# A change to a kernel

A Trainium2 kernel in Tile. Each change is traced through the code before it is run; then its result is given, and at the end why.

## The inputs

From the reference program:

~~~python
D_MODEL = 1024
BATCH = 1
SEQ = 1024
DEPTH = 1
CTX_LEN = 256
GRID_W = 64
D_CONV = 1024
CONV_W = 3
N_HEADS = 8
DK = 64
DV = 128
D_MLSTM = N_HEADS * DV
D_FF = 4 * D_MODEL
CHUNK = 128
N_DIR = 2
N_BRANCH = 2
EPS = 1e-6
STATE_SPLITS = (N_HEADS * DK, D_MLSTM, N_DIR * N_HEADS, N_DIR * N_HEADS)
REST_SPLITS = (N_HEADS * DK, D_MLSTM, D_CONV, D_CONV, D_CONV, N_BRANCH * D_MODEL)
COL_SPLITS = STATE_SPLITS + REST_SPLITS
D_IN = sum(COL_SPLITS)
N_STATE_COLS = sum(STATE_SPLITS)
COL_OFFSETS = tuple(np.cumsum(COL_SPLITS)[:-1].tolist())
STATE_OFFSETS = tuple(np.cumsum(STATE_SPLITS)[:-1].tolist())
F_GATE_OFFSET = N_HEADS * DK + D_MLSTM + N_DIR * N_HEADS
kernel_name = "hybrid_conv_mlstm_prefix_dit"
_drawn_inputs = setup_inputs
def setup_inputs(seed: int = 0) -> dict:
    key = jax.random.key(seed)
    ks = jax.random.split(key, 20)
    def nrm(k, shape, s):
        return jax.random.normal(k, shape, jnp.float32) * s
    b_in = nrm(ks[7], (DEPTH, D_IN), 0.02)
    b_in = b_in.at[:, F_GATE_OFFSET:F_GATE_OFFSET + N_DIR * N_HEADS].add(
        jnp.tile(jnp.linspace(3.0, 6.0, N_HEADS), N_DIR))
    return {
        "x": nrm(ks[0], (BATCH, SEQ, D_MODEL), 1.0),
        "c": nrm(ks[1], (BATCH, D_MODEL), 1.0),
        "ctx": nrm(ks[2], (BATCH, CTX_LEN, D_MODEL), 1.0),
        "c_ctx": nrm(ks[3], (D_MODEL,), 1.0),
        "w_mod": nrm(ks[4], (DEPTH, D_MODEL, 6 * D_MODEL), 0.5 * D_MODEL ** -0.5),
        "b_mod": nrm(ks[5], (DEPTH, 6 * D_MODEL), 0.02),
        "norm1_w": 1.0 + nrm(ks[6], (DEPTH, D_MODEL), 0.02),
        "w_in": nrm(ks[8], (DEPTH, D_MODEL, D_IN), D_MODEL ** -0.5),
        "b_in": b_in,
        "conv_w": nrm(ks[9], (DEPTH, CONV_W, D_CONV), 0.5),
        "mlstm_norm_w": 1.0 + nrm(ks[10], (DEPTH, D_MLSTM), 0.02),
        "w_conv_out": nrm(ks[11], (DEPTH, D_CONV, D_MODEL), D_CONV ** -0.5),
        "w_mlstm_out": nrm(ks[12], (DEPTH, D_MLSTM, D_MODEL), D_MLSTM ** -0.5),
        "w_out": nrm(ks[13], (DEPTH, D_MODEL, D_MODEL), D_MODEL ** -0.5),
        "norm2_w": 1.0 + nrm(ks[14], (DEPTH, D_MODEL), 0.02),
        "w_ff1": nrm(ks[15], (DEPTH, D_MODEL, D_FF), D_MODEL ** -0.5),
        "w_ff2": nrm(ks[16], (DEPTH, D_FF, D_MODEL), D_FF ** -0.5),
        "final_norm_w": 1.0 + nrm(ks[17], (D_MODEL,), 0.02),
    }
def setup_inputs(seed=0):
    import zlib
    import numpy as np
    out = dict(_drawn_inputs(seed))
    spreads = {}
    factors = {'ctx': 24.792,
     'c_ctx': 27.344,
     'norm1_w': 6.798,
     'mlstm_norm_w': 64.0,
     'norm2_w': 48.784,
     'final_norm_w': 8.045,
     'w_mlstm_out': 3.082}
    for name, (base, spread) in spreads.items():
        noise = np.random.default_rng([zlib.crc32(name.encode()), seed]).standard_normal(out[name].shape)
        drawn = base * np.exp(spread * noise) if base else spread * noise
        out[name] = __import__('jax').numpy.asarray(drawn.astype(out[name].dtype))
    for name, factor in factors.items():
        out[name] = (out[name] * factor).astype(out[name].dtype)
    return out
~~~

## The kernel

This version passes the check below. Parts that the changes do not touch are left out, as marked.

~~~python
from contextlib import ExitStack
import concourse.bass as bass
import concourse.tile as tile
from concourse import mybir
from concourse._compat import with_exitstack
F32 = mybir.dt.float32
F32R = mybir.dt.float32r
AF = mybir.ActivationFunctionType
ALU = mybir.AluOpType
PSUM = bass.MemoryType.PSUM
P = 128
D = 1024
KT = 8
T = 1024
TT = 8
NCTX = 2
H = 8
NF = 32
EPS = 1e-6
NPG = 37
NPG2 = 4
PUMP = 1300.0
F32N = (1, 2, 3, 4, 5, 8)
LO_G = (1, 4, 5, 6, 9, 11, 12, 15)
ORDER = (
# ... lines 26 to 32 left out
MOD_RATE = 0.16
YC = 448
U_K, U_Q, U_O, U_X, U_GC, U_GB, U_MA, U_MB = 0, 4, 8, 16, 24, 32, 40, 48
NUNIT = 56
COLS = {}
# ... lines 38 to 41 left out
NCOL = _off
CST = {}
# ... lines 44 to 49 left out
NCST = _off
@with_exitstack
def tile_block(ctx: ExitStack, tc: tile.TileContext, x, cx, w_mod1, w_mod, w_v0, w_v, w_unit, w_conv, w_mls, w_o, w_f1, w_f2, cols_d, rows_d, cst_d, out):
# ... lines 53 to 55 left out
        def __init__(self, e):
            self.e = e
        def __getattr__(self, name):
            f = getattr(self.e, name)
            def call(*a, **kw):
                i = f(*a, **kw)
                if pinned[0]:
                    tc.keep_in_program_order(i)
                return i
            return call
    V, A, G, PE, SY = Engine(nc.vector), Engine(nc.scalar), Engine(nc.gpsimd), Engine(nc.tensor), nc.sync
    cpool = ctx.enter_context(tc.tile_pool(name="cpool", bufs=1))
    dpool = ctx.enter_context(tc.tile_pool(name="dpool", bufs=1, space=bass.MemoryType.DRAM))
    pg = ctx.enter_context(tc.tile_pool(name="pg", bufs=NPG))
    ws = ctx.enter_context(tc.tile_pool(name="ws", bufs=2))
    def store(dst, src):
        nc.gpsimd.dma_start(dst, src)
    def dma(dst, src, pin=True):
        i = SY.dma_start(dst, src)
        if pin:
            tc.keep_in_program_order(i)
    uid = [0]
    def nm(s):
        uid[0] += 1
        return f"{s}_{uid[0]}"
    def page(shape, dt=F32, name="pg"):
        return pg.tile(shape, dt, tag="pg", name=nm(name))
    def half(name):
        return ws.tile([P, 512], F32, tag="half", name=nm(name), bufs=4)
    cols = cpool.tile([P, NCOL], F32, name="cols")
    cst0 = cpool.tile([P, NCST0], F32, name="cst0")
    cst1 = page([P, NCST - NCST0], name="cst1")
    def col(name, i=0, n=1):
        o = COLS[name][0] + i
        return cols[:, o : o + n]
    def C(name):
        o, n = CST[name]
        if o < NCST0:
            return cst0[:, o : o + n]
        return cst1[:, o - NCST0 : o - NCST0 + n]
    ident, flip = C("ident"), C("flip")
    mask = C("mask").rearrange("p (d t) -> p d t", d=2)
    def split(src, hi, lo, eng_hi=None, eng_lo=None, pin=False):
        p, pinned[0] = pinned[0], pinned[0] or pin
        V.tensor_copy(hi, src) if eng_hi is V else A.activation(hi, src, AF.Copy)
        (eng_lo or G).tensor_tensor(lo, src, hi.bitcast(F32), op=ALU.subtract)
        pinned[0] = p
    def load_w_now(src, eng_lo=None, eng_hi=None):
        n = 1024
        st = ws.tile([P, n], F32, tag="wst", name=nm("wst"))
        dma(st, src, pin=False)
        hi = ws.tile([P, n], F32R, tag="whi", name=nm("whi"))
        lo = ws.tile([P, n], F32R, tag="wlo", name=nm("wlo"))
        split(st, hi, lo, eng_hi, eng_lo)
        return hi, lo
    stream, ready = [], []
    def fetch(n=1):
        while stream and len(ready) < n:
            ready.append(load_w_now(*stream.pop(0)))
    def take():
        fetch(1)
        w = ready.pop(0)
        fetch(1)
        return w
    pumps = []
    credit = [0.0]
    def pump_one():
        while pumps:
            try:
                next(pumps[0])
                return
            except StopIteration:
                pumps.pop(0)
    def pump(ns):
        credit[0] += ns
        while credit[0] >= PUMP:
            credit[0] -= PUMP
            pump_one()
    def keep(f):
        def call(*a, **kw):
            p, pinned[0] = pinned[0], True
            f(*a, **kw)
            pinned[0] = p
        return call
    def drain():
        while pumps:
            pump_one()
    dma(cols, cols_d)
    ps_es = ExitStack()
    wm = ps_es.enter_context(tc.tile_pool(name="wm", bufs=2))
    psg = ctx.enter_context(tc.tile_pool(name="psg", bufs=3, space=PSUM))
    psm = ps_es.enter_context(tc.tile_pool(name="psm", bufs=1, space=PSUM))
    psg2, turn = [], [0]
    def bank(tag="g"):
        if tag == "g":
            pool = psg
            if psg2:
                pool = (psg, psg2[0])[turn[0] % 8 > 2]
                turn[0] += 1
            return pool.tile([P, 512], F32, tag="g", name=nm("psg"))
        return psm.tile([P, 512], F32, tag=tag, name=nm("ps" + tag), bufs=2 if tag == "o" else 1)
    sig = cpool.tile([P, 16], F32, name="sig")
    A.activation(sig, col("c2", 0, 16), AF.Sigmoid)
    sil = cpool.tile([P, 8, 2], F32, name="sil")
    V.tensor_tensor(sil, col("c2", 0, 16).rearrange("p (v k) -> p k v", v=2), sig.rearrange("p (v k) -> p k v", v=2), op=ALU.mult)
    silr = cpool.tile([P, 8, 4], F32R, name="silr")
    V.tensor_copy(silr[:, :, 0:2], sil)
    V.tensor_tensor(silr[:, :, 2:4], sil, silr[:, :, 0:2].bitcast(F32), op=ALU.subtract)
    sil4 = cpool.tile([P, 8, 4], F32, name="sil4")
    V.memset(sil4, 0.0)
    V.tensor_copy(sil4[:, :, 0:2], sil)
    eps_c = cpool.tile([P, 1], F32, name="eps_c")
# ... lines 168 to 170 left out
    def wide(st, eng_hi=None, eng_lo=None):
        hi, lo = page([P, 1024], F32R, "whi"), page([P, 1024], F32R, "wlo")
        split(st, hi, lo, eng_hi, eng_lo, pin=True)
        return hi, lo
    def load_wide(src, **kw):
        st = page([P, 1024], name="wst")
        dma(st, src)
        return wide(st, **kw)
    def load_wide_s(src, **kw):
        st = ws.tile([P, 1024], F32, tag="wst", name=nm("wst"))
        dma(st, src)
        return wide(st, **kw)
    dma(cst0, cst_d[:, :NCST0])
    def rstd_of(xt, scratch):
        ss = ws.tile([P, 1], F32, tag="ss", name=nm("ss"))
        keep(A.activation)(scratch, xt, AF.Square, accum_out=ss)
        sd = ws.tile([P, 1], F32, tag="sd", name=nm("sd"))
        A.activation(sd, ss, AF.Sqrt, bias=eps_c, scale=1.0 / D)
        rs = ws.tile([P, 1], F32, tag="rs", name=nm("rs"))
        V.reciprocal(rs, sd)
        return rs
    def transposed(tiles, k):
        b = bank(("m0", "o", "m1", "o")[k % 4])
        for j, t in enumerate(tiles):
            PE.transpose(b[:, j * P : (j + 1) * P], xs[t][:, k * P : (k + 1) * P], ident)
        return b[:, : len(tiles) * P]
    comb = ws.tile([4, 2], F32, tag="comb", name="comb", bufs=1)
# ... lines 198 to 200 left out
    mod1 = cpool.tile([P, 2, 2, 8], F32, name="mod1")
    bmod1 = col("bmod", 0, 16).rearrange("p (s k) -> p s k", s=2)
    def mod_load(n):
        w = page([P, 1024], name="wmod")
        dma(w, w_mod1[n // 2, n % 2])
        if n in F32N:
            return [(sil4, w)]
        hi, lo = [page([P, 1024], F32R, t_) if n % 2 else ws.tile([P, 1024], F32R, tag=t_, name=nm(t_)) for t_ in ("whi", "wlo")]
        A.activation(hi, w, AF.Copy)
        lows["o", n] = lambda: (G if n in LO_G else V).tensor_tensor(lo, w, hi.bitcast(F32), op=ALU.subtract)
        return [(silr, hi), (silr, lo)]
    def mod_rows(k):
        b = bank("o")[0:4, 0:256]
        for n in (2 * k, 2 * k + 1):
            ops = loads.pop(n)
            for j in range(4):
                for i, (a, w_) in enumerate(ops):
                    PE.matmul(b, a[:, 4 * (n % 2) + j, :], w_[:, j * 256 : j * 256 + 256], start=n % 2 == 0 and j == 0 and i == 0, stop=n % 2 == 1 and j == 3 and i == len(ops) - 1)
        return b
    def mod_cols(k, r):
        for s_ in range(2):
            PE.matmul(mcol[:, 4 * k + 2 * s_ : 4 * k + 2 * s_ + 2], r[:, s_ * P : (s_ + 1) * P], comb, start=True, stop=True)
        V.tensor_tensor(mod1[:, :, :, k], mcol[:, 4 * k : 4 * k + 4].rearrange("p (s v) -> p v s", s=2), bmod1[:, :, k][:, None, :].to_broadcast([P, 2, 2]), op=ALU.add)
        V.tensor_scalar(mod1[:, :, 1, k], mod1[:, :, 1, k], 1.0, col("n1", k), op0=ALU.add, op1=ALU.mult)
    hh_ = [page([P, T], F32R, "hh") for _ in range(KT)]
    hl_ = [page([P, T], F32R, "hl") for _ in range(KT)]
    def modulate(src, hi, sh, sc, i, keep=None):
        tmp = keep if keep is not None else half("mtmp")[:, : src.free_size()]
        if i % 2 and keep is None:
            A.activation(tmp, src, AF.Identity, bias=sh, scale=sc)
        else:
            V.tensor_scalar(tmp, src, sc, sh, op0=ALU.mult, op1=ALU.add)
        if hi is not None:
            A.activation(hi, tmp, AF.Copy)
        return tmp
    def modulate_split(src, hi, lo, sh, sc, i, keep=None):
        tmp = modulate(src, hi, sh, sc, i, keep)
        if hi is not None:
            (G if i % 2 else V).tensor_tensor(lo, tmp, hi.bitcast(F32), op=ALU.subtract)
    def cs_(k):
        return slice((k % 4) * 256, (k % 4) * 256 + 256)
    PASS = ((0, 0), (0, 1), (1, 0))
    def gemm_unit(w, act, rate=1.0):
        o = [bank(), bank()]
        for hf in range(2):
            for k in range(KT):
                for i, (a, b) in enumerate(PASS):
                    PE.matmul(o[hf], w[a][:, k * P : (k + 1) * P], act[b][k][:, hf * 512 : hf * 512 + 512], start=k == 0 and i == 0, stop=k == KT - 1 and i == 2)
                pump(650 * rate)
        return o
    hT = (hh_, hl_)
    def gemm_k(w, act, hf, o, k):
        for i, (a, b) in enumerate(PASS):
            for w_, o_ in zip(w, o):
                PE.matmul(o_, w_[a][:, k * P : (k + 1) * P], act[b][k][:, hf * 512 : hf * 512 + 512], start=k == 0 and i == 0, stop=k == KT - 1 and i == 2)
    def gemm_half(w, act, hf, o):
        for k in range(KT):
            gemm_k(w, act, hf, o, k)
    kb8 = cpool.tile([P, 4], F32, name="kb8")
    V.tensor_scalar(kb8, col("unit_b", U_K, 4), 0.125, None, op0=ALU.mult)
    def evac_k(p, kT, o, hf):
        A.activation(kT[:, hf * 512 : hf * 512 + 512], o, AF.Identity, bias=kb8[:, p : p + 1], scale=0.125)
    def evac_q(p, q2, o, hf):
        for hh in range(2):
            for dd in range(2):
                A.activation(
                    q2[hf][dd * 64 : dd * 64 + 64, hh, :], o[hh * 64 : hh * 64 + 64, :],
                    AF.Identity, bias=col("unit_b", U_Q + p)[hh * 64 : hh * 64 + 64, :],
                )
# ... lines 270 to 272 left out
    gb = wm.tile([P, 32], F32, name="gb", bufs=1)
    dma(gb, rows_d[0:1, 1024:1056].to_broadcast([P, 32]))
    gz = wm.tile([P, 2, 160], F32, tag="e", name="gz", bufs=3)
    def v_out(p):
        vb = wm.tile([P, 256], F32, tag="vb", name=nm("vb"), bufs=1)
        dma(vb, rows_d[0:1, p * 256 : p * 256 + 256].to_broadcast([P, 256]), pin=p == 0)
        va = [page([P, 2, 4, 129], name="va") for _ in range(2)]
        vc = wm.tile([P, 2, 2, 129], F32, tag="vc", name=nm("vc"), bufs=1)
        for t_ in (*va, vc):
            G.memset(t_[:, :, :, 128:129], 1.0)
        return va, vc, vb
    def load_v0(i):
        kn = min(3, KT - 3 * i)
        st = ws.tile([P, 1024], F32, tag="wst", name=nm("v0s"))[:, :864].rearrange("p (k n) -> p k n", n=288)
        dma(st[:, :kn, :], w_v0[:, 3 * i : 3 * i + kn, :])
        hi, lo = [ws.tile([P, 3, 288], F32R, tag=t_, name=nm(t_)) if i < 2 else page([P, 3, 288], F32R, t_) for t_ in ("whi", "wlo")]
        A.activation(hi[:, :kn, :], st[:, :kn, :], AF.Copy)
        lows["b", i] = lambda: V.tensor_tensor(lo[:, :kn, :], st[:, :kn, :], hi[:, :kn, :].bitcast(F32), op=ALU.subtract)
        return [(hi[:, k, :], lo[:, k, :]) for k in range(kn)]
    def begin_v(p):
        wts = []
        fetch(2)
        for _ in range(2):
            hi, lo = [w.rearrange("p (k n) -> p k n", n=256) for w in ready.pop(0)]
            wts += [(hi[:, k, :], lo[:, k, :]) for k in range(4)]
            fetch(1)
        return *v_out(p), wts, 256
# ... lines 300 to 313 left out
    def chunk_out(p, c, vs, o):
        va, vc, vb, _, _ = vs
        dst = va[c // 4][:, :, c % 4, 0:128] if c < 8 else vc[:, :, c - 8, 0:128]
        V.tensor_tensor(dst, o[:, 0:256].rearrange("p (h v) -> p h v", h=2), vb.rearrange("p (h v) -> p h v", h=2), op=ALU.add)
        if p == 0:
            for i in range(2):
                gd_ = (gz[:, i, 0:128].rearrange("p (d c h) -> p d c h", d=2, c=8)[:, :, c] if c < 8 else gz[:, i, 128:160].rearrange("p (d c h) -> p d c h", d=2, c=2)[:, :, c - 8])
                s_ = slice(i * 16, i * 16 + 16)
                V.tensor_tensor(gd_, o[:, 256 + i * 16 : 272 + i * 16].rearrange("p (d h) -> p d h", d=2), gb[:, s_].rearrange("p (d h) -> p d h", d=2), op=ALU.add)
    def proj_v(p):
        vs = begin_v(p)
        for c in (8, 9, 0, 1, 2, 3, 4, 5, 6, 7):
            chunk_out(p, c, vs, chunk_v(p, c, vs))
            if c == 5:
                fetch(1)
        return vs[:2]
# ... lines 330 to 344 left out
    def proj_q(p):
        q2 = [page([P, 2, 512], name="q2") for _ in range(2)]
        o = gemm_unit(take(), hT)
        for hf in range(2):
            evac_q(p, q2, o[hf], hf)
        return q2
    gt = {n_: cpool.tile([P, 160 if n_ == "a" else 128], F32, name="gt_" + n_) for n_ in ("a", "wk", "gd")}
    ga = gt["a"]
    gv = {n_: t_[:, 0:128].rearrange("p (d c h) -> p d c h", d=2, c=8) for n_, t_ in gt.items()}
    wkc = cpool.tile([P, 2, 2, 8], F32, name="wkc")
    md = cpool.tile([P, 8, 8], F32, name="md")
    hsT = [None] * H
    nmd = dpool.tile([2, P, P], F32, name="nmd")
    nmv = nmd.rearrange("i (d c h) t -> i d c h t", d=2, c=8)
    def gates():
        IF = cst1[:, 0:256]
# ... lines 361 to 364 left out
        def small(n):
            i = next(i for i in range(3) if used[i] + n <= 1024)
            used[i] += n
            return sm[i][:, used[i] - n : used[i]]
# ... lines 369 to 409 left out
        at = small(128)
# ... lines 411 to 466 left out
    wqz = [wm.tile([P, 2, 2, 128], F32, name=f"wqz{i}", bufs=1) for i in range(2)]
    for t_ in wqz:
        G.memset(t_, 0.0)
    def mlstm(p, va, vc, kT, kcT, q2):
        h0 = 2 * p
        cs = [page([P, 2, 4, 129], name="cs") for _ in range(2)]
        def C_(t, c):
            return t[c // 4][:, :, c % 4, :]
        def weighted_k(src, wk):
            kt_ = bank("u")
            PE.transpose(kt_[:, 0:128], src, ident)
            kw = wm.tile([P, 2, 2, 64], F32, tag="kw", name=nm("kw"))
            V.tensor_tensor(
                kw, kt_[:, 0:128].rearrange("p (h k) -> p h k", h=2)[:, :, None, :].to_broadcast([P, 2, 2, 64]),
                wk.rearrange("p d h -> p h d")[:, :, :, None].to_broadcast([P, 2, 2, 64]), op=ALU.mult)
            return kw.rearrange("p h d k -> p h (d k)")
# ... lines 483 to 501 left out
        def prep(c):
            e = wm.tile([P, 2, 2, 128], F32, tag="e", name=nm("e"), bufs=3)
            dma(e, nmv[0, :, c, h0 : h0 + 2, :].unsqueeze(0).to_broadcast([P, 2, 2, 128]), pin=False)
            w = wm.tile([P, 2, 128], F32, tag="w", name=nm("w"))
# ... lines 506 to 516 left out
        def scores(c, e):
            sd = []
            for hh in range(2):
                lo_ = slice(hh * 64, hh * 64 + 64)
                mt = bank(("m0", "m1")[hh])
                PE.matmul(mt[:, 0:128], kT[lo_, c * P : (c + 1) * P], q2[c // 4][lo_, hh, (c % 4) * P : (c % 4) * P + P], start=True, stop=True)
                sdt = wm.tile([P, 2, 128], F32, tag="sdt", name=nm("sdt"), bufs=3)
                keep(V.tensor_tensor)(sdt, mt[:, None, 0:128].to_broadcast([P, 2, 128]), e[:, :, hh], op=ALU.mult)
                sd.append(sdt)
            return sd
# ... lines 527 to 537 left out
        ssq = wm.tile([P, 2, 8], F32, tag="ssq", name=nm("ssq"), bufs=2)
        for c in range(8):
# ... lines 540 to 553 left out
            for hh in range(2):
                o2 = ots[hh][:, 0:258].rearrange("p (d v) -> p d v", d=2)
                dn = wm.tile([P, 2], F32, tag="dn", name=nm("dn"))
                V.tensor_tensor(dn, o2[:, :, 128], gv["gd"][:, :, c, h0 + hh], op=ALU.max)
                V.scalar_tensor_tensor(dn, o2[:, :, 128], -1.0, dn, op0=ALU.mult, op1=ALU.max)
                rcp = wm.tile([P, 2], F32, tag="rcp", name=nm("rcp"))
# ... lines 560 to 563 left out
                sq = wm.tile([P, 128], F32, tag="sq", name=nm("sq"), bufs=1)
# ... lines 565 to 586 left out
    TILES = (range(4), range(4, 8), range(8, 10))
    def feat(g, k):
        v, sl = (0, slice(g * 512, g * 512 + 512)) if g < 2 else (1, cs_(k))
        hi, lo = (hh_[k], hl_[k]) if g < 2 else (hch[k // 4], hcl[k // 4])
        return hi[:, sl], lo[:, sl], mod1[:, v, 0, k : k + 1], mod1[:, v, 1, k : k + 1]
    def load(t):
        xs[t] = page([P, D], name="x")
        dma(xs[t], x[t * P : (t + 1) * P, :] if t < 8 else cx[(t - 8) * P : (t - 7) * P, :])
    def square(t):
        xh = page([P, D], name="xh")
        ss = ws.tile([P, 1], F32, tag="ss", name=nm("ss"))
        A.activation(xh, xs[t], AF.Square, accum_out=ss)
        sd = ws.tile([P, 1], F32, tag="sd", name=nm("sd"))
        A.activation(sd, ss, AF.Sqrt, bias=eps_c, scale=1.0 / D)
        made["h", t] = xh, sd
    def hat(t):
        xh, sd = made.pop(("h", t))
        rs = ws.tile([P, 1], F32, tag="rs", name=nm("rs"))
        V.reciprocal(rs, sd)
        V.tensor_scalar(xh, xs[t], rs, None, op0=ALU.mult)
        xs[t] = xh
    def item(i):
# ... lines 609 to 630 left out
                for h_ in (hch, hcl):
                    h_ += [page([P, 1024], F32R, "hc") for _ in range(2)]
            made[op, n] = transposed(TILES[g], k)
        elif op == "u":
            hi, _, sh, sc = feat(g, k)
            made[op, n] = modulate(made.pop(("f", n)), hi, sh, sc, k)
        elif op == "j":
            hi, lo, _, _ = feat(g, k)
            (G if k % 2 else V).tensor_tensor(lo, made.pop(("u", n)), hi.bitcast(F32), op=ALU.subtract)
        elif op == "w":
            st = ws.tile([P, 1024], F32, tag="wst", name=nm("wst"))
            dma(st, w_unit[(U_K, U_Q)[n]])
            hi, lo = page([P, 1024], F32R, "whi"), page([P, 1024], F32R, "wlo")
            A.activation(hi, st, AF.Copy)
            lows["z", n] = lambda: V.tensor_tensor(lo, st, hi.bitcast(F32), op=ALU.subtract)
            wkq.append((hi, lo))
        elif op == "g":
            if k == 0:
                accs[g] = [bank(), bank()]
            gemm_k(wkq, hT, g, accs[g], k)
        elif op == "e":
            evac_k(0, kT0, accs[n][0], n)
            evac_q(0, q20, accs[n][1], n)
        elif op == "v":
            wv0.extend(load_v0(n))
        elif op == "t":
            made[op, n] = chunk_v(0, n, vs0)
        elif op == "s":
            chunk_out(0, n, vs0, made.pop(("t", n)))
        elif op == "C":
            dma(cst1, cst_d[:, NCST0:])
    pinned[0] = True
    for i in ORDER.split():
        item(i)
    pinned[0] = False
    pumps.append(gates())
    kT, kcT = proj_k(0)
    pumps.append(mlstm(0, *vs0[:2], kT, kcT, q20))
    for p in range(1, 4):
        va, vc = proj_v(p)
        kT, kcT = proj_k(p)
        q2 = proj_q(p)
        pumps.append(mlstm(p, va, vc, kT, kcT, q2))
    L, R = slice(0, 512), slice(512, 1024)
    homes = {}
    def home(n_, i, n, make, dt=F32, shape=(P, 1024)):
        if (n_, i % n) not in homes:
            homes[n_, i % n] = make(list(shape), dt, n_)
        return homes[n_, i % n]
    def leave(pre):
        for k in [k for k in homes if k[0].startswith(pre)]:
            del homes[k]
    def in_ws(shape, dt, name):
        return ws.tile(shape, dt, tag=name, name=nm(name))
    def in_mst(shape, dt, name):
        return pg2.tile(shape, dt, tag="mst", name=nm(name), bufs=1)
    def sub(o, a, b):
        V.tensor_tensor(o, a, b, op=ALU.subtract)
    def add(o, a, b):
        V.tensor_tensor(o, a, b, op=ALU.add)
    def quads(name, n):
        return [dpool.tile([n, P, w], F32, name=f"{name}{i}") for i, w in enumerate((512, 1024, 1024, 1024))]
    class Pairs:
        FACTOR = {1: ("a", 0, "B11"), 2: ("a", 4, "B21"), 3: ("s34", 4, "B22"), 4: ("d", 0, "T4"), 5: ("s12", 0, "T1"), 6: ("s12", 4, "T2"), 7: ("s34", 0, "T3")}
        def __init__(self, pre, n, rows, ops, early, e11, u4, e22, e12, e21, post):
            self.pre, self.n, self.rows, self.ops, self.early = pre, n, rows, ops, early
            self.e11, self.u4, self.e22, self.e12, self.e21, self.post = e11, u4, e22, e12, e21, post
            self.raw, self.aw, self.us, self.xb, self.wb = {}, {}, {}, {}, {}
        def home(self, n_, *a, **kw):
            return home(self.pre + n_, *a, **kw)
        def load_row(self, p, i, own=False):
            if p >= self.early:
                st = self.home("wst" if p % 2 else "wst2", i, 2, (lambda s_, d_, n_: in_ws(s_, d_, "wst")) if p % 2 else page)
            else:
                st = page([P, 1024], name="wst") if own else in_ws([P, 1024], F32, "wst")
            dma(st, self.rows(p)[i], pin=False)
            self.raw.setdefault(p, []).append(st)
        def load_pair(self, p):
            for i in range(2):
                self.load_row(p, i)
        def first_row(self, p):
            hi, lo = [self.home(t_, p, 2, lambda s_, d_, _: in_ws(s_, d_, t_), F32R) if p >= self.early else page([P, 1024], F32R, t_) for t_ in ("whi", "wlo")]
            split(self.raw[p][0], hi, lo, eng_lo=V)
            self.aw[p, "a"] = hi, lo
        def second_block(self, p):
            c = self.raw[p][1]
            t = self.home("a22", p, 2, page, F32R, (P, 2, 512)) if p else page([P, 2, 512], F32R, "a22")
            split(c[:, R], t[:, 0], t[:, 1], eng_lo=V)
            self.aw[p, "d"] = t[:, 0], t[:, 1]
        def sums(self, p):
            a, c = self.raw.pop(p)
            sub(a[:, L], a[:, L], c[:, L])
            add(c[:, L], c[:, L], c[:, R])
            sub(c[:, R], c[:, R], a[:, L])
            sub(a[:, R], a[:, R], c[:, R])
            self.aw[p, "f"] = c, a
        def sums_row(self, p, i):
            n_ = ("s12", "s34")[i]
            if p == 1:
                hi, lo = in_ws([P, 1024], F32R, "whi"), in_ws([P, 1024], F32R, "wlo")
            else:
                hi, lo = [self.home(t_, i, 2, page2, F32R) for t_ in ("sh", "sl")]
            split(self.aw[p, "f"][i], hi, lo, eng_lo=V)
            self.aw[p, n_] = hi, lo
        def second_row(self, p):
            for i in range(2):
                self.sums_row(p, i)
        def product(self, p, m, o, more=False):
            n_, k0, b_ = self.FACTOR[m]
            w = self.aw[p, n_]
            for k in range(4):
                for i, (a, b) in enumerate(PASS):
                    keep(PE.matmul)(o, w[a][:, (k0 + k) * P : (k0 + k + 1) * P], self.ops[b_, k][b], start=not more and k == 0 and i == 0, stop=k == 3 and i == 2, skip_group_check=True)
        def m1(self, p):
            self.xb[p] = fbank()
            self.product(p, 1, self.xb[p])
            self.us[p] = half("u2")
            A.copy(self.us[p], self.xb[p])
        def m2(self, p):
            self.product(p, 2, self.xb[p], more=True)
            self.e11(p, self.xb.pop(p))
        def m6(self, p):
            y = fbank()
            self.product(p, 6, y)
            add(self.us[p], y, self.us[p])
        def m7(self, p):
            self.wb[p] = fbank()
            self.product(p, 7, self.wb[p])
        def m5(self, p):
            z = fbank()
            self.product(p, 5, z)
            u4 = self.u4(p)
            add(u4, z, self.us[p])
            self.e22(p, self.wb[p], u4)
        def m3(self, p):
            v = fbank()
            self.product(p, 3, v)
            self.e12(p, v)
        def m4(self, p):
            self.product(p, 4, self.wb[p], more=True)
        def end_d(self, p):
            self.e21(p, self.wb.pop(p), self.us.pop(p))
        def steady(self, p0, last=None, each=lambda p: None):
            for p in range(p0, self.n):
                n = p + 1 if p + 1 < self.n else None
                if p > self.early:
                    self.end_d(p - 1)
                self.m1(p)
                if p == self.early:
                    self.end_d(p - 1)
                self.post(p - 1)
                self.m6(p)
                each(p)
                if n:
                    self.first_row(n)
                    self.second_block(n)
                    if n + 1 < self.n:
                        self.load_pair(n + 1)
                self.m2(p)
                if n and p > self.early:
                    self.sums(n)
                if n is None and last:
                    last()
                self.m7(p)
                each(p)
                self.m5(p)
                if p == self.early:
                    self.sums(n)
                if n:
                    self.sums_row(n, 0)
                self.m3(p)
                each(p)
                if n:
                    self.sums_row(n, 1)
                self.m4(p)
    bq, aq = quads("bq", 4), quads("aq", 4)
    first_rows = {}
    def right_rows(q, j, c, d, f12, f34):
        store(q[0][j], c[:, L])
        store(q[1][j], d)
        sub(f12[:, L], c[:, R], c[:, L])
        sub(f12[:, R], d[:, R], f12[:, L])
        store(q[2][j], f12)
        sub(f34[:, L], d[:, R], c[:, R])
        sub(f34[:, R], d[:, L], f12[:, R])
        store(q[3][j], f34)
    def o_unit(h):
        o = gemm_unit(take(), hT)
        while hsT[h] is None:
            pump_one()
        r = page([P, T], name="brow")
        for hf in range(2):
            s = slice(hf * 512, hf * 512 + 512)
            sg = half("sg")
            A.activation(sg, o[hf], AF.Sigmoid, bias=col("unit_b", U_O + h))
            V.tensor_tensor(r[:, s], sg, hsT[h][:, s], op=ALU.mult)
        if h < 4:
            first_rows[h] = r
        else:
            right_rows(bq, h - 4, first_rows.pop(h - 4), r, *[page([P, T], name="bsum") for _ in range(2)])
    for h in range(H - 1):
        o_unit(h)
    drain()
    ps_es.close()
    psg2.append(ctx.enter_context(tc.tile_pool(name="psg2", bufs=5, space=PSUM)))
    pg2 = ctx.enter_context(tc.tile_pool(name="pg2", bufs=NPG2))
    def page2(shape, dt=F32, name="pg2"):
        return pg2.tile(shape, dt, tag="pg2", name=nm(name))
    m2 = cpool.tile([P, 4, 8], F32, name="m2")
    ones_c = cpool.tile([P, 2], F32, name="ones_c")
    V.memset(ones_c, 1.0)
    def mod_rest():
        acc = page([P, D], name="macc")
        st = in_mst([P, D], F32, "mst")
        for s in range(4):
            for k in range(KT):
                dma(st, w_mod[k * P : (k + 1) * P, s * D : (s + 1) * D])
                yield
                if k == 0:
                    V.tensor_scalar(acc, st, sil[:, k, 0:1], None, op0=ALU.mult)
                else:
                    V.scalar_tensor_tensor(acc, st, sil[:, k, 0:1], acc, op0=ALU.mult, op1=ALU.add)
            yield
            b = fbank()
            for k in range(KT):
                PE.matmul(b[:, 2 * k : 2 * k + 2], acc[:, k * P : (k + 1) * P], ones_c, start=True, stop=True)
            V.tensor_tensor(m2[:, s], b[:, 0 : 2 * KT : 2], col("bmod", 16 + 8 * s, 8), op=ALU.add)
            if s == 2:
                V.scalar_tensor_tensor(m2[:, 2], m2[:, 2], 1.0, col("n2", 0, 8), op0=ALU.add, op1=ALU.mult)
    def grow(s, bs):
        g = page([P, D], name="grow")
        for hf in range(2):
            for k in range(4):
                PE.transpose(bs[hf][:, k * P : (k + 1) * P], m2[:, s, 4 * hf + k : 4 * hf + k + 1].to_broadcast([P, P]), ident)
            A.copy(g[:, hf * 512 : hf * 512 + 512], bs[hf])
        return g
    GATES = [(U_MB, j) for j in range(4)] + [(U_MA, j) for j in range(4)]
    HPAIRS = GATES + [(u, j) for j in range(4) for u in (U_X, U_GC, U_GB)]
    sgd = {u: dpool.tile([KT, P, D], F32, name=f"sg{u}") for u in (U_MB, U_MA)}
    hops = {}
    for k in range(4):
        hops["B11", k] = hh_[k][:, L], hl_[k][:, L]
        hops["B21", k] = hh_[4 + k][:, L], hl_[4 + k][:, L]
        hops["B22", k] = hh_[4 + k][:, R], hl_[4 + k][:, R]
        hops["T1", k] = hh_[k][:, R], hl_[k][:, R]
    hrow, hu4 = {}, {}
    def hb(p, i):
        u, j = HPAIRS[p]
        return col("unit_b", u + j + 4 * i)
    def rows_of(p, i):
        u = HPAIRS[p][0]
        n_ = ("Ha", "Hx", "Hy")[p] if p < HE else "Hx" if u in (U_X, U_GC) or (p < len(GATES) and p % 2 == 0) else "Ha"
        return home(n_, i, 2, page)
    def times(dst, o, b):
        V.scalar_tensor_tensor(dst, o, b, dst, op0=ALU.add, op1=ALU.mult)
    def h11(p, o):
        u, c = HPAIRS[p][0], rows_of(p, 0)
        if p < len(GATES):
            A.activation(c[:, L], o, AF.Sigmoid, bias=hb(p, 0))
        elif u == U_X:
            A.activation(c[:, L], o, AF.Identity, bias=hb(p, 0))
        else:
            times(c[:, L], o, hb(p, 0))
    def hu4_(p):
        hu4[p] = half("u4") if HPAIRS[p][0] in (U_GC, U_GB) else rows_of(p, 0)[:, R]
        return hu4[p]
    def h22(p, w, u4):
        u, d = HPAIRS[p][0], rows_of(p, 1)
        if p < len(GATES):
            add(d[:, R], w, u4)
        elif u == U_X:
            V.scalar_tensor_tensor(d[:, R], w, hb(p, 1), u4, op0=ALU.add, op1=ALU.add)
        else:
            tmp = half("tmp")
            add(tmp, w, u4)
            times(d[:, R], tmp, hb(p, 1))
    def h12(p, v):
        u, j = HPAIRS[p]
        c, u4 = rows_of(p, 0), hu4.pop(p)
        if p < len(GATES):
            add(c[:, R], v, u4)
            A.activation(c[:, R], c[:, R], AF.Sigmoid, bias=hb(p, 0))
            store(sgd[u][j], c)
        elif u == U_X:
            V.scalar_tensor_tensor(c[:, R], v, hb(p, 0), u4, op0=ALU.add, op1=ALU.add)
        else:
            add(u4, v, u4)
            times(c[:, R], u4, hb(p, 0))
    def h21(p, w, u2):
        u, j = HPAIRS[p]
        d = rows_of(p, 1)
        if p < len(GATES):
            add(d[:, L], w, u2)
            A.activation(d, d, AF.Sigmoid, bias=hb(p, 1))
            store(sgd[u][j + 4], d)
        elif u == U_X:
            V.scalar_tensor_tensor(d[:, L], w, hb(p, 1), u2, op0=ALU.add, op1=ALU.add)
        else:
            add(u2, w, u2)
            times(d[:, L], u2, hb(p, 1))
    def hpost(p):
        u, j = HPAIRS[p]
        if u == U_GC:
            for i in range(2):
                x_, a, n = home("Hx", i, 2, page), home("Ha", i, 2, page), j + 4 * i
                V.tensor_scalar(a, x_, col("cw", 8 + n), None, op0=ALU.mult)
                av = a.rearrange("p (r t) -> p r t", t=64)
                xv = x_.rearrange("p (r t) -> p r t", t=64)
                V.scalar_tensor_tensor(av[:, :, 1:64], xv[:, :, 0:63], col("cw", n), av[:, :, 1:64], op0=ALU.mult, op1=ALU.add)
                V.scalar_tensor_tensor(av[:, :, 0:63], xv[:, :, 1:64], col("cw", 16 + n), av[:, :, 0:63], op0=ALU.mult, op1=ALU.add)
        elif u == U_GB:
            right_rows(aq, j, home("Ha", 0, 2, page), home("Ha", 1, 2, page), home("Hx", 0, 2, page), home("Hx", 1, 2, page))
    HE = 3
    hp = Pairs("H", len(HPAIRS), lambda p: [w_unit[HPAIRS[p][0] + HPAIRS[p][1] + 4 * i] for i in range(2)], hops, HE, h11, hu4_, h22, h12, h21, hpost)
    for i in range(2):
        hp.load_row(0, i, own=True)
    hp.first_row(0)
    hp.second_block(0)
    hp.sums(0)
    hp.second_row(0)
    for i in range(2):
        hp.load_row(1, i)
    hp.first_row(1)
    ft = {i: [page([P, 2, 512], name="ft") for _ in range(2)] for i in ("T3", "T2", "T1", "T4")}
    def f_(i, k):
        return ft[i][k // 2][:, k % 2, :]
    for i, k0, s in (("T3", 4, R), ("T1", 0, R), ("T2", 0, L), ("T4", 4, L)):
        for k in range(4):
            add(f_(i, k), hh_[k0 + k][:, s].bitcast(F32), hl_[k0 + k][:, s].bitcast(F32))
    o_unit(H - 1)
    pinned[0] = True
    fb = [bank() for _ in range(8)]
    fturn = [0]
    def fbank():
        fturn[0] += 1
        return fb[(fturn[0] - 1) % 8]
    def h_operand(i):
        for k in range(0, 4, 2):
            if i != "T1":
                hi, lo = page([P, 2, 512], F32R, "oh"), page([P, 2, 512], F32R, "ol")
            for j in range(2):
                if i != "T1":
                    hops[i, k + j] = hi[:, j, :], lo[:, j, :]
                split(f_(i, k + j), *hops[i, k + j], eng_lo=V)
    hp.load_row(2, 0, own=True)
    hp.first_row(2)
    hp.raw.pop(2)
    for p in range(HE):
        hp.m1(p)
    for k in range(4):
        sub(f_("T3", k), f_("T3", k), f_("T1", k))
    for k in range(4):
        sub(f_("T1", k), f_("T1", k), f_("T2", k))
        add(f_("T2", k), f_("T3", k), f_("T2", k))
    h_operand("T2")
    for k in range(4):
        sub(f_("T4", k), f_("T4", k), f_("T2", k))
    hp.second_block(1)
    hp.sums(1)
    hp.sums_row(1, 0)
    for p in range(HE):
        hp.m2(p)
    for i in range(2):
        hp.load_row(2, i)
    h_operand("T3")
    hp.m6(0)
    hp.sums_row(1, 1)
    hp.m6(1)
    hp.m7(0)
    h_operand("T1")
    hp.m7(1)
    hp.m5(0)
    h_operand("T4")
    hp.m5(1)
    hp.second_block(2)
    hp.sums(2)
    hp.sums_row(2, 0)
    hp.m3(0)
    hp.sums_row(2, 1)
    hp.load_pair(3)
    hp.m3(1)
    hp.m4(0)
    hp.end_d(0)
    hp.m4(1)
    hp.end_d(1)
    hp.m6(2)
    hp.m7(2)
    hp.m5(2)
    hp.first_row(3)
    hp.second_block(3)
    hp.sums(3)
    hp.sums_row(3, 0)
    hp.m3(2)
    hp.load_pair(4)
    hp.sums_row(3, 1)
    hp.m4(2)
    pumps.append(mod_rest())
    def each(p):
        if p > HE:
            pump_one()
        if p == len(HPAIRS) - 2:
            drain()
    AHEAD = 3
    ORDER7 = (1, 6, 2, 7, 5, 4, 3)
    RIGHT = {1: (0, 0), 2: (1, 0), 3: (1, 1), 4: (3, 1), 5: (2, 0), 6: (2, 1), 7: (3, 0)}
    gemms = [(w_mls, bq, U_MB), (w_conv, aq, U_MA)]
    gsteps = [(g, m, k) for g in range(2) for m in ORDER7 for k in range(4)]
    gst, gmade = {}, {}
    def ring(n_, i, dt, n=4):
        return home("2" + n_, i, n, lambda s_, d_, _: (in_ws if i % n < 2 else page)(s_, d_, n_), dt)
    def gw(k, i):
        return home(f"Gw{i}", k, 4, page)
    def g_gather(i):
        g, m, k = gsteps[i]
        w, q, _ = gemms[g]
        a, b = gw(k, 0), gw(k, 1)
        if m == 1:
            dma(a, w[k * P : (k + 1) * P, :])
        elif m == 6:
            dma(b, w[(4 + k) * P : (5 + k) * P, :])
        st = ring("wst", i, F32, 6)
        t_, h_ = RIGHT[m]
        dma(st[:, R], q[t_][k][:, h_ * 512 : h_ * 512 + 512])
        l_ = {1: a[:, L], 6: st[:, L], 2: b[:, L], 7: a[:, L], 5: a[:, R], 4: b[:, R], 3: b[:, L]}[m]
        if m == 6:
            sub(a[:, L], a[:, L], a[:, R])
            sub(st[:, L], b[:, R], a[:, L])
        elif m == 7:
            sub(b[:, L], b[:, L], b[:, R])
            add(b[:, L], b[:, L], a[:, L])
        elif m == 5:
            add(a[:, R], a[:, R], b[:, R])
        gst[i] = l_, st[:, R]
    def g_prepare(i):
        hi, lo = ring("whi", i, F32R), ring("wlo", i, F32R)
        for src, s in zip(gst.pop(i), (L, R)):
            split(src, hi[:, s], lo[:, s], eng_lo=V)
        gmade[i] = hi, lo
    def g_first():
        for i in range(AHEAD):
            g_gather(i)
            g_prepare(i)
        g_gather(AHEAD)
    hp.steady(HE, g_first, each)
    hp.end_d(len(HPAIRS) - 1)
    c_ = fturn[0] % 8
    sets = [fb[(c_ + i) % 8] for i in range(4)], [fb[(c_ + 4 + i) % 8] for i in range(4)]
    gate = {}
    t2 = [None] * KT
    Mp = {}
    def gated(g, n, s, first):
        t = gate[g, n][:, s]
        st_ = [first] if first else []
        if g:
            st_.append(lambda: add(t2[n][:, s], t2[n][:, s], t))
        return st_
    def joined(hf, n):
        if (hf, n // 2) not in Mp:
            Mp[hf, n // 2] = page([P, 2, 512], F32R, "Mh"), page([P, 2, 512], F32R, "Ml")
        hi, lo = Mp[hf, n // 2]
        split(t2[n][:, hf * 512 : hf * 512 + 512], hi[:, n % 2], lo[:, n % 2], eng_lo=V)
    def mul(o, a, b):
        V.tensor_tensor(o, a, b, op=ALU.mult)
    def block(n_, j, pool=page):
        return home(n_, j // 2, 2, pool, F32, (P, 2, 512))[:, j % 2, :]
    for hf in range(2):
        stream += [(w_o[h_, q], V) for h_ in range(2) for q in range(4)]
    later = []
    for i, (g, m, k) in enumerate(gsteps):
        if i + AHEAD + 1 < len(gsteps):
            g_gather(i + AHEAD + 1)
        if i + AHEAD < len(gsteps):
            g_prepare(i + AHEAD)
        X = sets[(g + ORDER7.index(m)) % 2]
        ab = gmade.pop(i)
        for j in range(4):
            for n_, (a, b) in enumerate(PASS):
                keep(PE.matmul)(X[j], ab[a][:, j * P : (j + 1) * P], ab[b][:, R], start=m not in (2, 4) and k == 0 and n_ == 0, stop=k == 3 and n_ == 2, skip_group_check=True)
        if m == 1:
            if i == 0:
                hpost(len(HPAIRS) - 1)
                leave("H")
            for n in range(2 * k, 2 * k + 2):
                gate[g, n] = page([P, D], name="gate")
                dma(gate[g, n], sgd[gemms[g][2]][n])
                if g == 0:
                    t2[n] = gate[g, n]
        for _ in range(-(-len(later) // (4 - k))):
            later.pop(0)()
        if i == len(gsteps) - 3:
            fetch(1)
        if k < 3:
            continue
        U2, V22 = [[block(n_, j, page2) for j in range(4)] for n_ in ("Gu2", "Gv")]
        for j in range(4):
            if m == 1:
                A.copy(U2[j], X[j])
            elif m == 6:
                later.append(lambda j=j, X=X: add(U2[j], X[j], U2[j]))
            elif m == 2:
                later += gated(g, j, L, lambda j=j, X=X, g=g: mul(gate[g, j][:, L], X[j], gate[g, j][:, L]))
            elif m == 7:
                later.append(lambda j=j, X=X: add(V22[j], X[j], U2[j]))
            elif m == 5:
                U4 = [half("u4") for _ in range(4)] if j == 0 else U4
                later.append(lambda j=j, X=X, U4=U4: add(U4[j], X[j], U2[j]))
                later.append(lambda j=j, X=X: add(V22[j], X[j], V22[j]))
            elif m == 4:
                later.append(lambda j=j, X=X: add(U2[j], X[j], U2[j]))
            elif m == 3:
                later.append(lambda j=j, X=X, U4=U4: add(U4[j], X[j], U4[j]))
        if m == 2 and g:
            later += [lambda n=n: joined(0, n) for n in range(4)]
        if m == 5:
            for j in range(4):
                later += gated(g, 4 + j, R, lambda j=j, g=g: mul(gate[g, 4 + j][:, R], V22[j], gate[g, 4 + j][:, R]))
        elif m == 4:
            for j in range(4):
                later += gated(g, 4 + j, L, lambda j=j, g=g: mul(gate[g, 4 + j][:, L], U2[j], gate[g, 4 + j][:, L]))
            if g:
                later += [lambda n=n: joined(0, n) for n in range(4, KT)]
        elif m == 3:
            for j in range(4):
                later += gated(g, j, R, lambda j=j, g=g, U4=U4: mul(gate[g, j][:, R], U4[j], gate[g, j][:, R]))
    later += [lambda n=n: joined(1, n) for n in range(KT)]
    leave("G")
    leave("2")
    fturn[0] = 0
    fb = sets[0] + sets[1]
    pinned[0] = False
    g1 = []
    x1 = [None] * TT
    x1s = dpool.tile([TT, P, D], F32, name="x1s")
# ... lines 1164 to 1166 left out
    def feat2(fs, k):
        return fs[k // 2][:, k % 2, :]
    def part(i, k):
        return ops[i, k]
    def operand(i, src, later=False, **kw):
        todo = []
        for k in range(0, 4, 2):
            hi, lo = page([P, 2, 512], F32R, "oh"), page([P, 2, 512], F32R, "ol")
            for j in range(2):
                ops[i, k + j] = hi[:, j, :], lo[:, j, :]
                todo.append(lambda k=k, j=j: split(src(k + j), *part(i, k + j), eng_lo=V, **({n: e[j] for n, e in kw.items()})))
                if not later:
                    todo.pop(0)()
        return todo
# ... lines 1181 to 1198 left out
    def norm2(tg):
        hats = []
        for t in range(4 * tg, 4 * tg + 4):
            xh = page([P, D], name="xh")
            rs = rstd_of(x1[t], xh)
            V.tensor_scalar(xh, x1[t], rs, None, op0=ALU.mult)
            hats.append(xh)
            store(x1s[t], x1[t])
        return hats
    def h2_feature(hats, fs, k, b, e=None):
        for j, xh in enumerate(hats):
            PE.transpose(b[:, j * P : (j + 1) * P], xh[:, k * P : (k + 1) * P], ident)
        sh, sc = m2[:, 1, k : k + 1], m2[:, 2, k : k + 1]
        if k >= 4 or e is A:
            A.activation(feat2(fs, k), b, AF.Identity, bias=sh, scale=sc)
        else:
            V.tensor_scalar(feat2(fs, k), b, sc, sh, op0=ALU.mult, op1=ALU.add)
    def load_x1(tg):
        for t in range(4 * tg, 4 * tg + 4):
            x1[t] = page2([P, D], name="x1") if t < NPG2 else page([P, D], name="x1")
            dma(x1[t], x[t * P : (t + 1) * P, :])
    NP = NF // 2
# ... lines 1221 to 1223 left out
    def f11(p, o):
        fc[p] = home("Ffc", p, 2, page) if p >= fe else page([P, 1024], name="fc")
        A.activation(fc[p][:, L], o, AF.Relu)
    def f22(p, w, u4):
        fd[p] = home("Ffd", 0, 1, page) if p >= fe - 1 else page([P, 1024], name="fd")
        add(fd[p][:, R], w, u4)
    def f12(p, v):
        c = fc[p]
        add(c[:, R], v, c[:, R])
        A.activation(c[:, R], c[:, R], AF.Relu)
        A.activation(c, c, AF.Square)
        store(fq[0][p], c[:, L])
    def f21(p, w, u2):
        d = fd[p]
        add(d[:, L], w, u2)
        A.activation(d, d, AF.Relu)
        A.activation(d, d, AF.Square)
        store(fq[1][p], d)
    def fpost(p):
        c, d = fc.pop(p), fd.pop(p)
        g_, h_ = (home("Ff12", 0, 1, page), home("Ff34", 0, 1, in_mst)) if p != 1 else [page([P, 1024], name="f") for _ in range(2)]
        add(g_[:, L], c[:, R], d[:, R])
        sub(g_[:, R], g_[:, L], c[:, L])
        store(fq[2][p], g_)
        sub(h_[:, L], c[:, L], c[:, R])
        sub(h_[:, R], d[:, L], g_[:, R])
        store(fq[3][p], h_)
    fp = Pairs("F", NP, lambda p: [w_f1[p], w_f1[p + NP]], ops, fe, f11, lambda p: fc[p][:, R], f22, f12, f21, fpost)
    def some(n):
        for _ in range(n):
            if later:
                later.pop(0)()
# ... lines 1256 to 1259 left out
    for i in range(2):
        fp.load_row(0, i, own=True)
    hats = norm2(0)
    out_proj(1, 0, (lambda: fp.first_row(0), lambda: fp.load_row(1, 0, own=True), lambda: fp.second_block(0), lambda: (fp.sums(0), fp.second_row(0))))
    for k in range(KT):
        h2_feature(hats, f0, k, fbank())
    fp.load_row(1, 1, own=True)
    fp.load_row(2, 0, own=True)
    out_proj(1, 1, (
        lambda: (fp.first_row(1), fp.second_block(1)),
        lambda: operand("B11", lambda k: feat2(f0, k), eng_hi=(A, V)),
        lambda: (fp.first_row(2), fp.raw.pop(2), fp.sums(1)),
        lambda: operand("B21", lambda k: feat2(f0, 4 + k), eng_hi=(A, V)),
    ))
# ... lines 1274 to 1289 left out
    for i in range(2):
        fp.load_row(2, i)
    fp.sums_row(1, 0)
    for k in range(4):
# ... lines 1294 to 1324 left out
    fp.m5(2)
    fp.first_row(3)
    fp.second_block(3)
    fp.sums(3)
# ... lines 1329 to 1334 left out
    X, Y = fb[0:4], fb[4:8]
    SRC = {1: (0, 0), 2: (1, 0), 4: (1, 1), 5: (2, 0), 6: (2, 1), 7: (3, 0), 3: (3, 1)}
    wq = {}
    def quarter(q, k, dst=None):
        if dst is None:
            if k % 2 == 0:
                wq[q, k // 2] = page([P, 2, 512], name="wq")
            dst = wq[q, k // 2][:, k % 2, :]
        r = (k + NP * (q // 2)) * P
        dma(dst, w_f2[r : r + P, (q % 2) * 512 : (q % 2) * 512 + 512])
    def wblock(q, k):
        return wq[q, k // 2][:, k % 2, :]
# ... lines 1347 to 1376 left out
    def prepare(i):
        m, k = steps[i]
        st, b = sums2.pop(i)
        hi, lo = ring("whi", i, F32R), ring("wlo", i, F32R)
        if m in (2, 7, 4):
            split(st, hi, lo, eng_lo=V)
        else:
            split(st[:, L], hi[:, L], lo[:, L], eng_lo=V)
            split(b, hi[:, R], lo[:, R], eng_lo=V)
        made2[i] = hi, lo
    def step(i, ts, o, more):
        m, k = steps[i]
        ab = made2[i]
        for j in ts:
            for n_, (a, b) in enumerate(PASS):
                keep(PE.matmul)(o[j], ab[a][:, j * P : (j + 1) * P], ab[b][:, R], start=not more and k == 0 and n_ == 0, stop=k == NP - 1 and n_ == 2, skip_group_check=True)
    CUT = 288
    last_banks = Y[2][:, :CUT], Y[3][:, : 512 - CUT]
    def last_tile(i, c):
        m, k = steps[i]
        ab = made2[i]
        cols_ = slice(512, 512 + CUT) if c == 0 else slice(512 + CUT, 1024)
        for n_, (a, b) in enumerate(PASS):
            keep(PE.matmul)(last_banks[c], ab[a][:, 3 * P : 4 * P], ab[b][:, cols_], start=k == 0 and n_ == 0, stop=k == NP - 1 and n_ == 2, skip_group_check=True)
    AHEAD = 3
    def four(name):
        t = [page2([P, 2, 512], name=name) for _ in range(2)]
        return [t[j // 2][:, j % 2, :] for j in range(4)]
    def gated_sum(t, s, o, u=None):
        tmp = []
        def first():
            tmp.append(half("ftmp"))
            V.tensor_tensor(tmp[0], o, u if u is not None else g2[:, s], op=ALU.add if u is not None else ALU.mult)
        steps_ = [first]
        if u is not None:
            steps_.append(lambda: V.tensor_tensor(tmp[0], tmp[0], g2[:, s], op=ALU.mult))
        steps_.append(lambda: V.tensor_tensor(x1[t][:, s], x1[t][:, s], tmp[0], op=ALU.add))
        return steps_
    def load_rows(ts):
        for t in ts:
            x1[t] = page([P, D], name="x1")
            dma(x1[t], x1s[t])
    def finish(t):
        y = page([P, D], name="y")
        rs = rstd_of(x1[t], y)
        V.scalar_tensor_tensor(y, x1[t], rs, fw, op0=ALU.mult, op1=ALU.mult)
        store(out[t * P : (t + 1) * P, :], y)
    def first_steps():
        for i in range(AHEAD):
            gather(i)
            prepare(i)
        gather(AHEAD)
    fp.steady(fe, first_steps)
    fp.end_d(NP - 1)
    LAST = 4
# ... lines 1432 to 1485 left out
    for j in range(4):
# ... lines 1487 to 1490 left out
        ss = ws.tile([P, 4], F32, tag="ss4", name=nm("ss4"))
# ... lines 1492 to 1511 left out
        rs = ws.tile([P, 2], F32, tag="rs2", name=nm("rs2"))
# ... lines 1513 to 1521 left out
    def units(w):
        k, n = w.shape
        return np.ascontiguousarray(w.reshape(KT, P, n // P, P).transpose(2, 1, 0, 3).reshape(n // P, P, KT * P))
    def colv(v):
        return v.reshape(-1, P).T
# ... lines 1527 to 1561 left out
    def rows128(a):
        return np.concatenate([a, np.zeros((P - a.shape[0], a.shape[1]))], axis=0)
# ... lines 1564 to 1580 left out
def kernel(**inputs):
# ... lines 1582 to 1588 left out
    for name, a in _layout({k: _np.asarray(v) for k, v in inputs.items()}).items():
        arrays[f"in_{name}_dram"] = a
        args.append(nc.dram_tensor(f"in_{name}_dram", a.shape, _mybir.dt.from_np(a.dtype), kind="ExternalInput").ap())
    args.append(nc.dram_tensor("out_0_dram", (T, D), F32, kind="ExternalOutput").ap())
# ... lines 1593 to 1597 left out
~~~

## The check

Each version is built for the chip and then run in the instruction-level simulator with its race detector on. The run must end, and the outputs must be finite and agree with the reference within bounds. A version can fail by a data race, a semaphore race, a deadlock, NaN or inf, wrong values, a read of memory that it has not written, or a refusal by the build. The simulator fills memory that was never written with NaN and refuses most reads of bytes that still belong to an earlier tile. Tile gives a tile its slot at its first write; tiles of one tag take their slots in the order in which the code first writes them, while other ready work may be reordered; a deadlock over slots is found when the kernel is built.

## Change 1, to the kernel above

~~~diff
--- before.py
+++ after.py
@@ -828,7 +828,7 @@
             first_rows[h] = r
         else:
             right_rows(bq, h - 4, first_rows.pop(h - 4), r, *[page([P, T], name="bsum") for _ in range(2)])
-    for h in range(H - 1):
+    for h in range(H - 2):
         o_unit(h)
     drain()
     ps_es.close()
@@ -951,6 +951,7 @@
     for i in range(2):
         hp.load_row(1, i)
     hp.first_row(1)
+    o_unit(H - 2)
     ft = {i: [page([P, 2, 512], name="ft") for _ in range(2)] for i in ("T3", "T2", "T1", "T4")}
     def f_(i, k):
         return ft[i][k // 2][:, k % 2, :]
~~~

### Trace

1. Hunk 1: `for h in range(H - 2)` leaves `o_unit` for h = 0..5 before `drain()`, where it was 0..6. Hunk 2: `o_unit(H - 2)`, h = 6, now follows `hp.first_row(1)`. The moved call touches `stream`/`ready`, ws tags `wst`, `whi`, `wlo` (bufs=2), tag `half`, tag `pg` (`brow`, `bsum`), two `g` banks, `hsT[6]`, `first_rows[2]` and index 2 of each `bq` quarter.

2. PSUM banks. After `psg2.append(...)`, `bank()` picks `(psg, psg2[0])[turn[0] % 8 > 2]`. Unit 6 takes turns 0,1 (psg). Unit 7 takes turn 2 (psg) and turn 3 (psg2). `fb` takes turns 4..11: 4,5,6,7 in psg2, 8,9,10 in psg, 11 in psg2, which is five of psg2 and three of psg. Any eight consecutive turns give 5 + 3, matching bufs 5 and 3. Closed.

3. Does unit 6 still find its inputs? `hsT[6]` comes from the mlstm generators, and `drain()` finishes those before the call, so `while hsT[h] is None` falls through. `pump()` in `gemm_unit` meets an empty `pumps` and `pump_one` does nothing. `first_rows.pop(2)` finds the entry stored by h = 2. `bq` is made before both calls. `hh_`/`hl_` are only read up to here. Closed.

4. Weight queue. `take()` does `fetch(1)`, pops one, then `fetch(1)` again. Each take leaves one prefetched entry while `stream` lasts. `begin_v` also ends at one, and `proj_q` takes once after it, so a surplus would drain. After h = 5, `ready` = [unit 6] and unit 7 is still in `stream`. In the earlier version h = 6 ran before the `hp` loads, so unit 7's `wst` was loaded and split before `hp` asked for `wst`. Its later take found an empty stream, because `w_o` is appended only much further down. The line filling `stream` with the U_O units is not printed, but `o_unit(7)` needs its weight from it.

5. Which tiles hold `wst` at the new place? `hp.load_row(0, i, own=True)` uses pages. `hp.load_row(1, i)` has p = 1 < HE = 3 and own=False, so it goes to `in_ws([P, 1024], F32, "wst")`: row 0 and row 1 take both slots of bufs=2. `first_row(1)` reads row 0 only and writes pages. Both rows stay in `raw[1]`; their later readers are `hp.second_block(1)` (row 1), `hp.sums(1)` (both, in place), `hp.sums_row(1, 0)` (c = row 1) and `hp.sums_row(1, 1)` (a = row 0). All of those stand after `o_unit(H - 1)`.

6. `o_unit(6)` now runs its take: unit 6 is popped, `fetch(1)` calls `load_w_now` for unit 7, which asks for a third `wst` by `dma(st, src, pin=False)`. It needs row 0 or row 1 released. Could the scheduler run the later readers first, since they do not read unit 7? `second_block(1)` writes a page and `sums(1)` works in place, so neither takes a slot of `wst`, `whi` or `wlo`. The earliest release is row 1's, after `sums_row(1, 0)`.

7. `sums_row(1, 0)` has p == 1, so `hi, lo = in_ws([P, 1024], F32R, "whi"), in_ws(..., "wlo")`. Order of first writes in tag `whi`: unit 6, unit 7, s12 of p = 1, s34 of p = 1. Tiles of one tag are first written in code order, so s12's `whi` cannot precede unit 7's. Unit 7's `whi` is written by `A.activation(hi, src, AF.Copy)` or `V.tensor_copy` from its `st`, which waits for the `wst` slot. The ring is: unit 7 `wst` -> release of row 1 -> `sums_row(1, 0)` -> s12 `whi` -> unit 7 `whi` -> unit 7 `wst`.

8. Does the other slot break the ring? Row 0 is freed only by `sums_row(1, 1)`, whose `whi` is the fourth in the tag, still behind unit 7's. It does not. An extra free `whi` slot would not help either, since the blockage is the order of first writes within the tag.

9. Remaining places. `hsT[6]`, the `first_rows[2]` row and unit 6's pages now overlap the six to eight `hp` pages; the `pg` total cannot be formed from the printed lines. `bq` stores of index 2 still precede `g_gather` reads in code and are tracked. No operand changes engine or memory.

10. Weighing: values, banks and PSUM use hold. The slot ring in steps 6 to 8 exists on every schedule and involves only printed calls. Forecast: the build should report a slot deadlock while unit 7's `wst` waits on the p = 1 rows.

Verdict before the run: it deadlocks (chance of passing: 4 in 100).

### Result

The version deadlocked.

~~~text
DeadlockException: Deadlock detected!
Tile wst_1002_5113 (needed by I-5114, InstDMACopy from kernel.py::74) is waiting for a slot of tag 'wst' of pool 'ws' (bufs=2); all of that tag's slots are held by wst_998_5105, wst_999_5107.
If the tiles on a line above must be live at the same time, raise bufs= for their tag or give some of them another tag.
  line 1594, in kernel: with _tile.TileContext(nc) as tc:
~~~

## Trying a fix

Steps 5 to 8 found this: `wst_1002` is unit 7's weight, and `wst_998` and `wst_999` are the two p = 1 rows. The repair must load unit 7 before those rows; `fetch(2)` after the shortened loop does so and keeps `o_unit(H - 2)` where it was moved.

~~~diff
--- before.py
+++ after.py
@@ -831,4 +831,5 @@
     for h in range(H - 2):
         o_unit(h)
+    fetch(2)
     drain()
     ps_es.close()
~~~

Units 6 and 7 then fill the two `whi` and two `wlo` slots, and their `wst` tiles are released by the splits before the p = 1 rows arrive. Both later calls of `take()` load nothing, provided that `stream` ends with unit 7, as is likely. The new risk is the `pg` total: about 31 of 37 pages by the printed lines at unit 6, though left-out lines may hold more. That leaves a moderate margin. Chance of passing: 88 in 100.

The patched version passed the check.

The pass confirms that `fetch(2)` before the rows breaks the ring, a cure with no added wait; the patched version was not run on a chip. "The repair must load unit 7 before those rows" is too strong: `own=True` on the p = 1 loads would put them in pages, untested. The patch leaves unit 7's load and split before `drain()`. The page count of 31 and the end of `stream` rested on left-out lines.

## Why change 1 failed

The deciding rule is the task's own: tiles of one tag are first written in code order, so a free `whi` slot could not have let the later sums pass unit 7. Before the change, the call for h = 6 stood ahead of the two `load_row(1, i)` calls, and its `take()` had unit 7's `wst` written and split before either row asked for a slot.

On a chip. The build stops while the instructions are being ordered, so no program exists and nothing reaches a chip.

The trace in hindsight. The forecast was right, and steps 4 to 8 decided it and hold. One link rested on lines not printed, the filling of `stream` with the output-gate units; the message's third request for `wst` agrees with it. Step 9's open `pg` total is not settled by the message, which names only `wst`; the patched version passed with the moved call in place, so the pages did not block it there.

To carry over. When a call that prefetches for the next call is moved past loads into the same pool tag, count the slots still held at that prefetch, and check whether the holders' last readers need a later tile of a tag in which the prefetch must be written first.
